# A change to a kernel

A Trainium2 kernel in raw Bass. Each change is traced through the code before it is run; then its result is given, and at the end why.

## The inputs

From the reference program:

~~~python
D_MODEL = 1024
BATCH = 1
SEQ = 256
DEPTH = 2
CHUNK = 64
N_BRANCH = 4
BR_WIDTH = D_MODEL // 4
POOL_WINDOWS = (2, 4, 8, 16)
POOL_GROUPS = len(POOL_WINDOWS)
POOL_GW = BR_WIDTH // POOL_GROUPS
DIFF_HEADS = 4
DIFF_QK_DIM = BR_WIDTH // (2 * DIFF_HEADS)
DIFF_V_DIM = 2 * DIFF_QK_DIM
ROPE_THETA = 10000.0
Q_BLOCK = 128
CONV_WIDTH = 31
SGU_LEN = 128
SGU_GROUPS = 4
SGU_GW = BR_WIDTH // SGU_GROUPS
D_FF = 2816
N_EXPERTS = 8
TOP_K = 2
D_FF_EXPERT = 3584
N_DENSE = (DEPTH + 1) // 2
N_MOE = DEPTH // 2
EPS = 1e-6
NEG_INF = -1e30
IN_A = BR_WIDTH
IN_Q = DIFF_HEADS * 2 * DIFF_QK_DIM
IN_K = DIFF_HEADS * 2 * DIFF_QK_DIM
IN_V = DIFF_HEADS * DIFF_V_DIM
IN_C = 2 * BR_WIDTH
IN_D = 2 * BR_WIDTH
D_IN = IN_A + IN_Q + IN_K + IN_V + IN_C + IN_D
kernel_name = "hybrid_gated_pool_diffattn_conv_sgu_moe"
~~~

The reference program's inputs, by name, type and shape:

~~~text
x: float32 [1, 256, 1024]
norm1_g: float32 [2, 1024]
w_in: float32 [2, 1024, 2048]
w_gate: float32 [2, 1024, 4096]
b_gate: float32 [2, 4096]
w_branch: float32 [2, 4, 256, 1024]
w_out: float32 [2, 1024, 1024]
pool_w: float32 [2, 4, 64, 64]
pool_scale: float32 [2, 256]
attn_qn_g: float32 [2, 32]
attn_kn_g: float32 [2, 32]
lam_q1: float32 [2, 32]
lam_k1: float32 [2, 32]
lam_q2: float32 [2, 32]
lam_k2: float32 [2, 32]
attn_subln_g: float32 [2, 64]
conv_w: float32 [2, 31, 256]
conv_b: float32 [2, 256]
conv_ln_g: float32 [2, 256]
conv_ln_b: float32 [2, 256]
sgu_ln_g: float32 [2, 256]
sgu_ln_b: float32 [2, 256]
sgu_w: float32 [2, 4, 128, 128]
sgu_b: float32 [2, 4, 128]
norm2_g: float32 [2, 1024]
ffn_w1: float32 [1, 1024, 2816]
ffn_w3: float32 [1, 1024, 2816]
ffn_w2: float32 [1, 2816, 1024]
moe_router: float32 [1, 1024, 8]
moe_w1: float32 [1, 8, 1024, 3584]
moe_w3: float32 [1, 8, 1024, 3584]
moe_w2: float32 [1, 8, 3584, 1024]
~~~

## The kernel

This version passes the check below. Parts that the changes do not touch are left out, as marked.

~~~python
import math
from contextlib import ExitStack
import numpy as np
import concourse.bass as bass
from concourse import mybir
F32 = mybir.dt.float32
F32R = mybir.dt.float32r
I32 = mybir.dt.int32
ALU = mybir.AluOpType
ACT = mybir.ActivationFunctionType
AX = mybir.AxisListType.X
P = 128
D = 1024
T = 256
TT = T // P
KT = D // P
# ... lines 17 to 28 left out
FE = 3584
E = 8
US = 256
S_DENSE = FF // US
SLOTS = 3
HI = 3
LO = 3
LO_AHEAD = 2
CAP = 128
MU = 512
S_MOE = FE // MU
STEPS = E * S_MOE
HALF = 1024
AHEAD = 6
SMALL = (1, 3, 5, 7)
HEAD = 2
LEAD = 2
FEW = 64
WHOLE_Q = 2
WHOLE_STEPS = (0, 2, 4, 6)
LAST_Q = 3
FEW_K = 2 * WHOLE_Q - 4
MORE = 8
RAW = MORE + SLOTS - 1
EPS = 1e-6
MASKED = -1e30
SCALE = QK ** -0.5
IN_COL = {"pa": 0, "q": 256, "k": 512, "v": 768, "ca": 1024, "cg": 1280, "du": 1536, "dv": 1792}
IN_ORDER = ["q", "k", "v", "pa", "cg", "ca", "dv", "du"]
TOK_PARTS = ("q", "k", "v", "dv")
BR_ORDER = [0, 3, 2, 1]
PC_BG, PC_PS, PC_CB, PC_CG, PC_CBB, PC_CW = 0, 32, 34, 36, 38, 40
PC = PC_CW + 2 * TAPS
C_ID, C_TRI, C_COS, C_SIN, C_INV, C_IOTA = 0, 128, 256, 288, 320, 832
C_WANT = C_IOTA + 128
C_TOK = C_WANT + 8
C_TIE = C_TOK + TT
C_N = C_TIE + 8
ARENA = 19040
def shape_constants():
    c = np.zeros((P, C_N), np.float32)
    c[:, C_ID:C_ID + P] = np.eye(P, dtype=np.float32)
    c[:, C_TRI:C_TRI + P] = np.triu(np.ones((P, P), np.float32), 1)
    pos = np.arange(T, dtype=np.float32)
    inv = (1.0 / (np.float32(10000.0) ** (np.arange(0, QK, 2, dtype=np.float32) / np.float32(QK)))).astype(np.float32)
    ang = (pos[:, None] * inv[None, :]).astype(np.float32)
    for t in range(TT):
        c[:, C_COS + 16 * t:C_COS + 16 * t + 16] = np.cos(ang[P * t:P * t + P])
        c[:, C_SIN + 16 * t:C_SIN + 16 * t + 16] = np.sin(ang[P * t:P * t + P])
    for g, w in enumerate((2, 4, 8, 16)):
        row = 1.0 / np.minimum(np.arange(T) + 1, w).astype(np.float32)
        c[64 * (g % 2):64 * (g % 2) + 64, C_INV + T * (g // 2):C_INV + T * (g // 2) + T] = row
    c[:, C_IOTA:C_IOTA + P] = np.arange(P)
    for t in range(TT):
        c[:, C_TOK + t] = np.arange(P * t, P * t + P)
    by_count = list(SMALL) + [p for p in range(1, E) if p not in SMALL] + [0]
    c[:, C_TIE:C_TIE + E] = np.arange(E) / 16 + np.where(np.arange(E) == HEAD, 2 * T, 0)
# ... lines 86 to 91 stand in the diff
        self.units, self.index = [], {}
        self.split, self.splits = {}, []
        self.acc_units = 0
    def job(self, key, bank):
        self.jobs[key] = (bank, self.uses[bank])
        self.uses[bank] += 1
    def unit(self, key, used):
        n = len(self.units)
        self.index[key] = n
        self.units.append((key, used))
        if key[0] != "out" or key[2] > 0:
            self.split[n] = len(self.splits)
            self.splits.append(n)
    def acc(self):
        self.acc_units += 1
        return ("acc", self.acc_units)
def make_plan():
    p = Plan()
    for l in range(L):
        p.job(("par", l), 1 + l)
    p.job("gains", 3)
    p.job(("wsT", 0), 0)
    p.job(("wsT", 1), 3)
    def ffn(key, steps):
        for b in range(4):
            p.job(("y", key, b), b)
        for s in range(steps + 1):
            if s < steps:
                for j, w in enumerate(("h1", "h3")):
                    p.job((w, key, s), 4 + 2 * (s % 2) + j)
                    p.unit((w, key, s), ("ready", (w, key, s)))
            if s >= 1:
                p.unit(("w2", key, s - 1), ("ready", ("y", key, 3)) if s == steps else p.acc())
    for l in range(L):
        for j in range(4):
            p.job(("n1", l, j), 4 + j)
        for i, w in enumerate(IN_ORDER):
            p.job((w, l), 4 + i % 4)
            p.unit(("in", l, w), ("ready", (w, l)))
        p.job(("qT", l), 0)
        p.job(("kT", l), 1)
        for g in range(16):
            p.job(("g", l, g), 4 + g % 4)
            p.unit(("gate", l, g), ("ready", ("g", l, g)))
        for qb in (1, 0):
            for b in range(4):
                p.job(("s", l, qb, b), b)
        p.job(("pool", l), 0)
        p.job(("sv", l), 1)
        for b in range(3):
            p.job(("aT", l, b), b)
        p.job(("o", l), 3)
        p.job(("mean", l), 2)
        p.job(("ybT", l), 0)
        p.job(("var", l), 3)
        for i in BR_ORDER:
            for q in range(4):
# ... lines 149 to 154 left out
        if l == 0:
            for j in range(4):
                p.job(("n2", l, j), 4 + j)
# ... lines 158 to 171 left out
LAST = {p: SEQ.index((p, S_MOE - 1)) for p in range(E)}
# ... lines 173 to 191 left out
def trunk_kernel(nc, x, norm1_g, w_in, w_gate, b_gate, w_branch, w_out, pool_w, pool_scale,
# ... lines 193 to 198 left out
    with ExitStack() as ctx:
        def sb(name, shape, dt=F32):
            return ctx.enter_context(nc.sbuf_tensor(name, shape, dt))
        def sem(name):
            return ctx.enter_context(nc.semaphore(name))
        bank = [ctx.enter_context(nc.psum_tensor(f"bank{b}", [P, 512], F32)) for b in range(8)]
# ... lines 205 to 209 left out
        merged = shared8k[:, :].rearrange("p (k t) -> p k t", k=KT)
        h_hi = sb("h_hi", [P, KT, T], F32R)
        h_lo = sb("h_lo", [P, KT, T], F32R)
# ... lines 213 to 228 left out
        gates = mix(4 * KT, T)
# ... lines 230 to 235 left out
        gain_rows = arena[0:2 * KT, 0:L * P].rearrange("r (l p) -> r l p", l=L)
        gains = sb("gains", [P, L, 2, KT])
        par_rows = arena[0:PC, L * P:2 * L * P].rearrange("r (l p) -> r l p", l=L)
        par = sb("par", [P, L, PC])
        router = sb("router", [P, KT, E])
# ... lines 241 to 349 left out
        lg2 = sb("lg2", [P, TT, E])
        diff = sb("diff", [P, TT])
        ed = sb("ed", [P, TT])
        den = sb("den", [P, TT])
        wt1 = sb("wt1", [P, TT])
        wt2 = sb("wt2", [P, TT])
        gate = sb("gate", [P, TT, E + 2])
        loaded = [sem(f"slot{i}_loaded") for i in range(SLOTS)]
        first_loaded = sem("first_loaded")
        first_hi = sem("first_hi")
        first_lo = sem("first_lo")
        raw_loaded = [sem(f"raw{i}_loaded") for i in range(RAW)]
        g_row_loaded = sem("g_row_loaded")
        half_hi_done = sem("half_hi_done")
        half_lo_done = sem("half_lo_done")
        half_used = sem("half_used")
        sil_done = sem("sil_done")
        prod_done = sem("prod_done")
        turned = sem("turned")
        acth_done = sem("acth_done")
        act_done = sem("act_done")
        gathered = sem("gathered")
        hg_hi = sem("hg_hi")
        hg_ready = sem("hg_ready")
        ys_copied = sem("ys_copied")
        x_added = sem("x_added")
        x_stored = sem("x_stored")
        of_token_ready = sem("of_token_ready")
        of_slot_ready = sem("of_slot_ready")
        of_slot_copied = sem("of_slot_copied")
        y_whole = sem("y_whole")
        y_joined = sem("y_joined")
        scattered = sem("scattered")
        xn_stored = sem("xn_stored")
        rows_gathered = [sem(f"rows{i}_gathered") for i in range(2)]
        last_summed = sem("last_summed")
        ready = [sem(f"bank{b}_ready") for b in range(8)]
        drained = [sem(f"bank{b}_drained") for b in range(8)]
        acc_unit_used = sem("acc_unit_used")
        x_loaded = [sem(f"x{t}_loaded") for t in range(TT)]
        ident_ones = sem("ident_ones")
        ident_set = sem("ident_set")
        gains_loaded = sem("gains_loaded")
        const_loaded = sem("const_loaded")
        rows_loaded = sem("rows_loaded")
        bcast_loaded = sem("bcast_loaded")
        ws_loaded = sem("ws_loaded")
        bd_loaded = sem("bd_loaded")
        dve_step = sem("dve_step")
        act_step = sem("act_step")
        pads_zero = sem("pads_zero")
        ones_set = sem("ones_set")
        eps_set = sem("eps_set")
        bd_zero = sem("bd_zero")
        ws_lower = sem("ws_lower")
        x_part = sem("x_part")
        rms_ready = sem("rms_ready")
# ... lines 407 to 412 stand in the diff
        all_lo = sem("all_lo")
        act_ready = sem("act_ready")
        y_hi_ready = sem("y_hi_ready")
        y_ready = sem("y_ready")
        m_hi_ready = sem("m_hi_ready")
        m_ready = sem("m_ready")
        act_hi_dve = sem("act_hi_dve")
        xn_ready = sem("xn_ready")
        qk_squared = sem("qk_squared")
        qk_summed = sem("qk_summed")
        qk_rooted = sem("qk_rooted")
        rot_ready = sem("rot_ready")
        z_shifted = sem("z_shifted")
        z_rooted = sem("z_rooted")
        z_normed = sem("z_normed")
        zu_ready = sem("zu_ready")
        attn_loaded = sem("attn_loaded")
        lam_summed = sem("lam_summed")
        lam_exped = sem("lam_exped")
        nmax_ready = sem("nmax_ready")
        exp_ready = sem("exp_ready")
        a_ready = sem("a_ready")
        o_squared = sem("o_squared")
        o_summed = sem("o_summed")
        o_rooted = sem("o_rooted")
        o_normed = sem("o_normed")
        conv_ready = sem("conv_ready")
        c_shifted = sem("c_shifted")
        c_squared = sem("c_squared")
        c_normed = sem("c_normed")
        yc_ready = sem("yc_ready")
        pooled_ready = sem("pooled_ready")
        merged_ready = sem("merged_ready")
        diff_ready = sem("diff_ready")
        ed_ready = sem("ed_ready")
        weight_step = sem("weight_step")
        order_ready = sem("order_ready")
        perm_ready = sem("perm_ready")
        sent = sem("sent")
        fold_set = sem("fold_set")
        z_copied = sem("z_copied")
        z_folded = sem("z_folded")
        eye_set = sem("eye_set")
        h_few_zero = sem("h_few_zero")
        gate_ready = sem("gate_ready")
        chosen_ready = sem("chosen_ready")
        most_ready = sem("most_ready")
        pick_ready = sem("pick_ready")
        def wait_free(pe, key):
            b, n = plan.jobs[key]
            if n > 0:
                pe.wait_ge(drained[b], n)
        def wait_ready(eng, key):
            b, n = plan.jobs[key]
            eng.wait_ge(ready[b], n + 1)
        def wait_drained(eng, key):
            b, n = plan.jobs[key]
            eng.wait_ge(drained[b], n + 1)
        def bank_of(key):
            return bank[plan.jobs[key][0]]
        def signals(ins, sems, key):
            ins.then_inc(sems[plan.jobs[key][0]], 1)
# ... lines 475 to 515 left out
        def parts(pe, key, pattern, k):
            m = plan.split[plan.index[key]]
            wait_lo(pe, m)
            return (w_hi[:, m % HI, :].rearrange(pattern, k=k), w_lo[:, m % LO, :].rearrange(pattern, k=k))
        def acc_at(key, s):
            return plan.units[plan.index[("w2", key, s)]][1][1]
# ... lines 522 to 542 left out
        def drams(key):
# ... lines 544 to 556 left out
            _, which, s = key
# ... lines 558 to 645 left out
            for dst, src in ((slg[:, :, :], sgu_ln_g), (slb[:, :, :], sgu_ln_b)):
                pool.dma_start(dst, src.partition_broadcast(P)).then_inc(bcast_loaded, 16)
            for g in range(4):
                h = 64 * (g % 2)
                pool.dma_start(sgub[h:h + 64, :, g // 2, :], sgu_b[:, g].partition_broadcast(64)).then_inc(bcast_loaded, 16)
            pool.wait_ge(bd_zero, 1)
            for g in range(4):
                h = 64 * (g % 2)
                pool.dma_start(pool_bd[h:h + 64, :, g // 2, h:h + 64], pool_w[:, g].rearrange("l c d -> c l d")).then_inc(bd_loaded, 16)
            pool.dma_start(router[:, :, :], moe_router[0].rearrange("(k p) e -> p k e", p=P)).then_inc(bcast_loaded, 16)
            pool.wait_ge(ws_loaded, 16 * L)
            for l in range(L):
                pool.affine_select(out=ws[:, l, :, :], in_=ws[:, l, :, :], compare_op=ALU.is_ge, fill=0.0, base=0,
                                   pattern=[[0, 4], [-1, P]], channel_multiplier=1).then_inc(ws_lower, 1)
            def fetch_rows(e):
                rows = FEW if e in SMALL else CAP
                pool.wait_ge(of_slot_copied, e + 1)
                pool.wait_ge(gathered, max(4, 2 * (e - 1)))
                pool.indirect_dma_start(xn[0:rows, e % 2, :], None, xn_rows,
                                        bass.IndirectOffsetOnAxis(ap=slot_token[0:rows, e:e + 1], axis=0)).then_inc(rows_gathered[e % 2], 16)
            pool.wait_ge(x_stored, 16 * TT)
            pool.wait_ge(xn_stored, 16 * TT)
            for e in range(E):
                if e % 2 == 0 and e + 2 < E:
                    fetch_rows(e + 2)
                    fetch_rows(e + 3)
                if e in SMALL:
                    pool.wait_ge(y_joined, e // 2 + 1)
                else:
                    pool.wait_ge(y_whole, e // 2 + 1)
                if e >= 1:
                    pool.wait_ge(scattered, 16 * e)
                slots = slice(0, FEW if e in SMALL else CAP)
                pool.indirect_dma_start(out[0], bass.IndirectOffsetOnAxis(ap=slot_token[slots, e:e + 1], axis=0),
                                        y_slot[e % 2][slots, :], None, compute_op=ALU.add).then_inc(scattered, 16)
            pool.wait_ge(scattered, 16 * E)
        @block.tensor
        def _(pe):
            def transposes(key, pairs):
                wait_free(pe, key)
                for o, i in pairs:
                    n = i.shape[0]
                    last = pe.transpose(o, i, ident[0:n, 0:n])
                signals(last, ready, key)
            def norm_transposes(l, which):
                for t in range(TT):
                    for j in range(4):
                        if j % 2 == 0:
                            pe.wait_ge(xn_ready, 2 * TT * (2 * l + (which == "n2")) + 2 * t + j // 2 + 1)
                        if t == 0:
                            wait_free(pe, (which, l, j))
                        for k in (2 * j, 2 * j + 1):
                            last = pe.transpose(bank_of((which, l, j))[:, T * (k % 2) + P * t:T * (k % 2) + P * t + P],
                                                xn[:, t, P * k:P * k + P], ident)
                        if t == TT - 1:
                            signals(last, ready, (which, l, j))
            def three(out_, a, b, start, stop):
# ... lines 703 to 715 stand in the diff
                signals(last, ready, key)
            def tok_unit(key, ukey, k_guard=None):
                if plan.index[ukey] == 0:
                    w, wl = (part[:, 0, :].rearrange("p (k c) -> p k c", k=KT) for part in (w_hi, w_lo))
                else:
                    w, wl = parts(pe, ukey, "p (k c) -> p k c", KT)
                wait_free(pe, key)
                for t in range(TT):
                    for k in range(KT):
                        if plan.index[ukey] == 0 and t == 0 and k == 0:
# ... lines 726 to 733 stand in the diff
                signals(last, ready, key)
            def acc_unit(ukey, ykey, lhs, first, final):
                whole = ukey[0] == "out" and ukey[2] == 0
                if whole:
                    w = wait_raw(pe, plan.index[ukey]).rearrange("p (k d) -> p k d", k=2)
                else:
                    w, wl = parts(pe, ukey, "p (k d) -> p k d", 2)
                for t in range(TT):
                    for n in range(2):
                        b = 2 * t + n
                        cols = slice(512 * n, 512 * n + 512)
                        if first:
                            wait_free(pe, ("y", ykey, b))
                        for k in range(2):
                            start, stop = first and k == 0, final and k == 1
                            if whole:
                                last = pe.matmul(bank[b][:, :], lhs(k, t), w[:, k, cols], start=start, stop=stop)
                            else:
                                last = three(bank[b][:, :], lhs(k, t), (w[:, k, cols], wl[:, k, cols]), start, stop)
                        if final:
                            signals(last, ready, ("y", ykey, b))
                if not final:
                    last.then_inc(acc_unit_used, 1)
            def ffn(key, steps, k_guard=None):
                for s in range(steps + 1):
                    if s < steps:
                        feat_unit(("h1", key, s), ("h1", key, s), k_guard if s == 0 else None)
                        feat_unit(("h3", key, s), ("h3", key, s), None)
                    if s >= 1:
                        pe.wait_ge(act_ready, s)
                        acc_unit(("w2", key, s - 1), key,
                                 lambda k, t: tuple(a[:, (s - 1) % 2, T * k + P * t:T * k + P * t + P] for a in (act_hi, act_lo)),
                                 s == 1, s == steps)
            def scores(l, qb):
                for b in range(4):
                    wait_free(pe, ("s", l, qb, b))
                keys = P * (qb + 1)
                for c in range(CT):
                    for b in range(4):
                        rows = slice(QK * b, QK * b + QK)
                        last = pe.matmul(bank[b][:, T * c:T * c + keys], qT[rows, c, P * qb:P * qb + P],
                                         kT[rows, c, 0:keys], start=True, stop=True)
                        if c == CT - 1:
                            signals(last, ready, ("s", l, qb, b))
            def turn_rotated(l):
                pe.wait_ge(rot_ready, l + 1)
                for i, dst in enumerate(("qT", "kT")):
                    transposes((dst, l), [(bank_of((dst, l))[:, T * c + P * t:T * c + P * t + P],
                                           rot[:, t, i, P * c:P * c + P]) for c in range(CT) for t in range(TT)])
            def pool_groups(l):
                pe.wait_ge(pooled_ready, l + 1)
                pe.wait_ge(bd_loaded, 16 * 4)
                wait_free(pe, ("pool", l))
                for c in range(CT):
                    last = pe.matmul(bank_of(("pool", l))[:, T * c:T * c + T], pool_bd[:, l, c, :], pooled[:, c, :],
                                     start=True, stop=True)
                signals(last, ready, ("pool", l))
            def mix_positions(l):
# ... lines 792 to 801 left out
                signals(last, ready, ("sv", l))
            def channel_mean(l, key, src):
# ... lines 804 to 806 left out
                signals(last, ready, (key, l))
# ... lines 808 to 813 left out
            def attend(l):
# ... lines 815 to 823 left out
                signals(last, ready, ("o", l))
# ... lines 825 to 852 left out
            def branch(l, n, i):
                pe.wait_ge(y_ready, 4 * l + n + 1)
                w, wl = parts(pe, ("branch", l, i), "p (k d) -> p k d", CT)
                for q in range(4):
# ... lines 857 to 864 left out
                    signals(last, ready, key)
            pe.wait_ge(ident_set, 1)
            pe.wait_ge(gains_loaded, 16 * 2)
            transposes("gains", [(bank_of("gains")[:, 2 * KT * l:2 * KT * l + 2 * KT], gain_rows[:, l, :]) for l in range(L)])
            for _ in range(7):
                pe.transpose(bank_of(("n1", 0, 3))[:, 0:P], ident, ident)
            for l in range(L):
                norm_transposes(l, "n1")
                for i, w in enumerate(IN_ORDER):
                    (tok_unit if w in TOK_PARTS else feat_unit)((w, l), ("in", l, w), ("n1", l) if i == 0 else None)
# ... lines 875 to 899 left out
                if l == 0:
                    norm_transposes(l, "n2")
                    ffn("dense", S_DENSE, k_guard=("n2", 0))
# ... lines 903 to 909 left out
            for t in range(TT):
                for k in range(KT):
                    if k % 4 == 0:
                        wait_drained(pe, ("xT", 2 * t + k // 4))
                    last = pe.matmul(lg[:, t, :], xT[:, t, P * k:P * k + P], router[:, k, :], start=(k == 0), stop=(k == KT - 1))
            signals(last, ready, "logits")
# ... lines 916 to 923 left out
            signals(pe.matmul(full[:, 0:E], ones[:, :], chosen[:, 1, now], start=False, stop=True), ready, "most")
# ... lines 925 to 927 left out
            signals(pe.matmul(spot[:, E:2 * E], ones[:, :], chosen[:, 0, now], start=False, stop=True), ready, "places")
# ... lines 929 to 1113 left out
                            last = pe.transpose(bank[j][:, T * (k % 2) + P * t:T * (k % 2) + P * t + P], xn[:, t, P * k:P * k + P], ident)
                    last.then_inc(all_turned, 1)
                pe.wait_ge(all_lo, 4)
                for i in range(STEPS + 1):
                    if i >= 1:
                        pe.wait_ge(prod_done, i)
                        for t in range(TT):
                            for c in range(4):
                                last = pe.transpose(bank[4 + t][:, P * c:P * c + P], sil[:, t, P * c:P * c + P], ident)
                            if i == 1 and t == 0:
                                last.then_inc(gathered, 2 * E - 2)
                        last.then_inc(turned, 1)
                        pe.wait_ge(act_done, i)
                    if i < STEPS:
                        inner("h1", i, [(tiles[t], 4 + t) for t in range(TT)], int)
                        inner("h3", i, [(tiles[t], 6 + t) for t in range(TT)], int)
                    if i >= 1:
                        if i >= 2:
                            pe.wait_ge(x_added, 4 * (i - 1))
                        outer(i - 1, lambda c: [(act4_hi[:, c, toks], act4_lo[:, c, toks], 2 * t) for t, toks in enumerate(tiles)], int,
                              True, True)
            pe.wait_ge(xn_ready, 2 * TT * 2 * L)
            for c in range(2):
                gather(0, c, 5 + 2 * c)
            pe.wait_ge(most_ready, 1)
            pe.wait_ge(fold_set, 1)
            pe.wait_ge(eye_set, 1)
            most_tokens = pe.value_load(most_i[0:1, 0:1])
            with pe.If(most_tokens < CAP + 1):
                gathered_experts()
            with pe.Else():
                all_tokens()
        @block.scalar
        def _(act_e):
            steps = [0]
            def step(ins):
                steps[0] += 1
                ins.then_inc(act_step, 1)
                act_e.wait_ge(act_step, steps[0])
            fn = act_e.activation
            done = [0]
            def hi_until(m):
                while done[0] <= min(m, n_split - 1):
                    split_hi(done[0])
                    done[0] += 1
            def after(key):
                hi_until(plan.split[plan.index[key]] + HI)
            for c0, src in ((0, norm1_g), (KT, norm2_g)):
                act_e.dma_start(gain_rows[c0:c0 + KT, :, :], src.rearrange("l (k p) -> k l p", p=P)).then_inc(gains_loaded, 16)
            def copy_out(key, dst, func=ACT.Identity, **kw):
                wait_ready(act_e, key)
                signals(fn(dst, bank_of(key)[:, 0:dst.free_size()] if len(dst.shape) == 2 else
                           bank_of(key)[:, 0:dst.shape[1] * dst.shape[2]].rearrange("p (a b) -> p a b", a=dst.shape[1]),
                           func, **kw), drained, key)
            def norm(l, which):
                n = 2 * l + (which == "n2")
                first = {0: ("in", 0, "q"), 1: ("h1", "dense", 0), 2: ("in", 1, "q"), 3: None}[n]
# ... lines 1171 to 1177 stand in the diff
                    if n == 0:
                        act_e.wait_ge(x_loaded[t], 16)
                        step(fn(squares, x_tok[:, t, :], ACT.Square, accum_out=ssq[:, t, 0:1]))
                        fn(rms[:, t:t + 1], ssq[:, t, 0:1], ACT.Sqrt, scale=1.0 / D, bias=eps[:, :]).then_inc(rms_ready, 1)
                        continue
                    for h in range(2):
                        act_e.wait_ge(x_part, 4 * (n - 1) + 2 * t + h + 1)
                        step(fn(squares[:, 512 * h:512 * h + 512], x_tok[:, t, 512 * h:512 * h + 512], ACT.Square,
                                accum_out=ssq[:, t, h:h + 1]))
                        if h == 0:
                            step(fn(rms0[:, t:t + 1], ssq[:, t, 0:1], ACT.Identity, scale=1.0 / D, bias=eps[:, :]))
                        if n == 3 and t == 1 and h == 0:
                            wait_lo(act_e, plan.split[max(u for u in range(len(plan.units)) if u % SLOTS == SLOTS - 1)])
                            copy_out(("xT", 0), xT[:, 0, 0:512], ACT.Copy)
                            copy_out(("xT", 2), xT[:, 1, 0:512], ACT.Copy)
                    fn(rms[:, t:t + 1], ssq[:, t, 1:2], ACT.Sqrt, scale=1.0 / D, bias=rms0[:, t:t + 1]).then_inc(rms_ready, 1)
                if n == 0:
                    split_first_hi()
                    done[0] = 1
                    wait_drained(act_e, "gains")
                else:
                    hi_until(m + 1)
                if n == 3:
                    return
                for j in range(4):
                    if n == 0 and j == 2:
                        split_rest_hi()
                    wait_ready(act_e, (which, l, j))
# ... lines 1206 to 1212 stand in the diff
                    for b in range(4):
                        wait_ready(act_e, ("s", l, 0, b))
                        signals(fn(sc0[:, b::4, :], bank[b][:, :].rearrange("p (c k) -> p c k", c=CT)[:, :, 0:P], ACT.Identity),
                                drained, ("s", l, 0, b))
                if g == 1:
                    wait_ready(act_e, ("pool", l))
                    for c in range(CT):
                        last = fn(yT[0][:, c, :], bank_of(("pool", l))[:, T * c:T * c + T], ACT.Copy,
                                  scale=par[:, l, PC_PS + c:PC_PS + c + 1])
                    signals(last, drained, ("pool", l))
                if g in (2, 3):
                    qb = 3 - g
                    sc = sc1 if qb else sc0
                    act_e.wait_ge(nmax_ready, 2 * l + g - 1)
                    for m in range(MAPS):
                        last = fn(sc[:, m, :], sc[:, m, :], ACT.Exp, scale=SCALE, bias=nmax[:, qb, m:m + 1],
                                  accum_out=esum[:, qb, m:m + 1])
                    last.then_inc(exp_ready, 1)
                if g == 4 and l == 0:
                    act_e.wait_ge(lam_summed, 1)
                    fn(lame[:, :, :], lams[:, :, :], ACT.Exp).then_inc(lam_exped, 1)
                if g == 7:
                    for b in range(3):
                        copy_out(("aT", l, b), aT[:, 4 * b:4 * b + 4, :])
                if g == 9:
                    wait_ready(act_e, ("o", l))
                    fn(osq[:, :, :], bank_of(("o", l))[:, :].rearrange("p (m d) -> p m d", m=MAPS), ACT.Square).then_inc(o_squared, 1)
                    act_e.wait_ge(o_summed, l + 1)
                    fn(orms[:, :], oss[:, :], ACT.Sqrt, scale=1.0 / VD, bias=eps[:, :]).then_inc(o_rooted, 1)
                if g == 12:
                    y_hi(l, 0)
                    y_hi(l, 1)
                    act_e.wait_ge(c_shifted, l + 1)
                    fn(csq[:, :, :], cy[:, :, :], ACT.Square).then_inc(c_squared, 1)
                if g == 13:
                    copy_out(("ybT", l), yT[1][:, :, :])
                    wait_ready(act_e, ("var", l))
                    signals(fn(crms[:, :], bank_of(("var", l))[:, 0:T], ACT.Sqrt, bias=eps[:, :]), drained, ("var", l))
            def ffn(key, nsteps):
                hi_until(plan.split[plan.index[("h1", key, 0)]] + HI - 1)
                for s in range(nsteps + 1):
                    for w in ("h1", "h3", "w2"):
                        ukey = (w, key, s - (w == "w2"))
                        if ukey not in plan.index:
                            continue
                        if w == "h1":
                            wait_ready(act_e, ukey)
                            if s >= 2:
                                act_e.wait_ge(act_ready, s - 1)
                            signals(fn(sil[:, s % 2, :], bank_of(ukey)[:, :], ACT.Silu), drained, ukey)
                        if w == "w2" and s == nsteps:
                            step(fn(rms0[:, 0:1], eps[:, :], ACT.Sqrt))
                            hi_until(plan.split[plan.index[ukey]] + 1)
                        else:
                            after(ukey)
            def y_hi(l, n):
                i = BR_ORDER[n]
# ... lines 1270 to 1280 left out
            def m_hi(l, u):
# ... lines 1282 to 1284 left out
                else:
                    wait_used(act_e, plan.index[("out", l, 1)])
                fn(act_hi[:, (u + 1) % 2, :], merged_of(u), ACT.Copy).then_inc(m_hi_ready, 1)
            act_e.wait_ge(eps_set, 1)
            for l in range(L):
                norm(l, "n1")
                for w in IN_ORDER:
# ... lines 1292 to 1310 left out
                    elif w == "dv":
# ... lines 1312 to 1314 left out
                        signals(last, drained, key)
# ... lines 1316 to 1333 left out
                for g in range(16):
# ... lines 1335 to 1339 left out
                    signals(last, drained, ("g", l, g))
# ... lines 1341 to 1350 left out
                for u in range(1, 4):
                    hi_until(plan.split[plan.index[("out", l, u)]])
                    m_hi(l, u)
                norm(l, "n2")
# ... lines 1355 to 1451 left out
                    turn = 0 if (i == 0 and done == ("h3", 1, 1)) else i + 1 if done == ("w2", 1, 1) else STEPS
                    if turn < STEPS:
                        act_e.wait_ge(turned, turn + 1)
                        for t in range(TT):
                            last = fn(act4_hi[:, :, P * t:P * t + P], bank[4 + t][:, :].rearrange("p (c n) -> p c n", c=4), ACT.Copy)
                        last.then_inc(acth_done, 1)
                    next_hi_all(u)
            act_e.wait_ge(most_ready, 1)
            most_tokens = act_e.value_load(most_i[0:1, 0:1])
            with act_e.If(most_tokens < CAP + 1):
                gathered_experts()
            with act_e.Else():
                all_tokens()
        @block.vector
        def _(dve):
            steps = [0]
            tt, ts, stt = dve.tensor_tensor, dve.tensor_scalar, dve.scalar_tensor_tensor
            def step(ins):
                steps[0] += 1
                ins.then_inc(dve_step, 1)
                dve.wait_ge(dve_step, steps[0])
            lows = [0]
            def lo_until(m):
                while lows[0] <= min(m, n_split - 1):
                    split_lo(lows[0])
                    lows[0] += 1
            def at(key):
                return plan.split[plan.index[key]]
            FIRST = {0: ("in", 0, "q"), 1: ("h1", "dense", 0), 2: ("in", 1, "q")}
            def norm(l, which):
                n = 2 * l + (which == "n2")
                if n == 3:
                    for t in range(TT):
                        key = ("xT", 2 * t + 1)
                        wait_ready(dve, key)
                        signals(dve.tensor_copy(xT[:, t, 512:1024], bank_of(key)[:, :]), drained, key)
                for t in range(TT):
                    dve.wait_ge(rms_ready, TT * n + t + 1)
                    step(dve.reciprocal(rstd[:, t:t + 1], rms[:, t:t + 1]))
                    if n == 3:
                        dve.wait_ge(g_row_loaded, 16)
                    for h in range(2):
                        cols = slice(512 * h, 512 * h + 512)
                        if n == 3:
                            stt(out=xn[:, t, cols], in0=x_tok[:, t, cols], scalar=rstd[:, t:t + 1], in1=g_row[:, cols],
                                op0=ALU.mult, op1=ALU.mult).then_inc(xn_ready, 1)
                        else:
                            ts(xn[:, t, cols], x_tok[:, t, cols], rstd[:, t:t + 1], None, ALU.mult).then_inc(xn_ready, 1)
                if n == 0:
                    wait_ready(dve, "gains")
                    signals(dve.tensor_copy(gains[:, :, :, :].rearrange("p l i k -> p (l i k)"), bank_of("gains")[:, 0:L * 2 * KT]),
                            drained, "gains")
                    wait_drained(dve, "gains")
                    split_first_lo()
                    lows[0] = 1
                if n == 3:
                    return
# ... lines 1509 to 1520 stand in the diff
                for t in range(TT):
                    for n in range(2):
                        k = ("y", key, 2 * t + n)
                        xs = x_tok[:, t, 512 * n:512 * n + 512]
                        wait_ready(dve, k)
                        tt(xs, bank_of(k)[:, :], xs, ALU.add).then_inc(drained[2 * t + n], 1)
                        wait_drained(dve, k)
                        dve.sem_inc(x_part, 1)
            def rope_sums(l):
                dve.wait_ge(qk_squared, l + 1)
                dve.tensor_reduce(qk_ss[:, :], qk_sq[:, :, :], AX, ALU.add).then_inc(qk_summed, 1)
            def rope_scale(l):
                dve.wait_ge(qk_rooted, l + 1)
                step(dve.reciprocal(qk_rstd[:, :], qk_rms[:, :]))
                flat = "p t i (m d) -> p (t i m) d"
                step(tt(qk_raw[:, :, :, :].rearrange(flat, d=QK), qk_raw[:, :, :, :].rearrange(flat, d=QK),
                        qk_rstd[:, :].unsqueeze(2).to_broadcast([P, TT * 2 * MAPS, QK]), ALU.mult))
                for i in range(2):
                    v = qk_raw[:, :, i, :].rearrange("p t (m d) -> p t m d", d=QK)
                    last = tt(v, v, qkg[:, l, i, :].unsqueeze(1).unsqueeze(1).to_broadcast([P, TT, MAPS, QK]), ALU.mult)
                step(last)
            def rope_turn(l, part):
                v = qk_raw[:, :, :, :].rearrange("p t i (m d) -> p t (i m) d", d=QK)
                r = rot[:, :, :, :].rearrange("p t i (m d) -> p t (i m) d", d=QK)
                lo, hi = slice(0, 16), slice(16, 32)
                c = cos.unsqueeze(2).to_broadcast([P, TT, 16, 16])
                s = sin.unsqueeze(2).to_broadcast([P, TT, 16, 16])
                if part == 0:
                    tt(ra[:, :, :, :], v[:, :, :, lo], c, ALU.mult)
                    step(tt(rb[:, :, :, :], v[:, :, :, hi], s, ALU.mult))
                    step(tt(r[:, :, :, lo], ra[:, :, :, :], rb[:, :, :, :], ALU.subtract))
                else:
                    tt(ra[:, :, :, :], v[:, :, :, hi], c, ALU.mult)
                    step(tt(rb[:, :, :, :], v[:, :, :, lo], s, ALU.mult))
                    tt(r[:, :, :, hi], ra[:, :, :, :], rb[:, :, :, :], ALU.add).then_inc(rot_ready, 1)
            def pooling(l):
                now = slice(PPAD, PPAD + T)
                wait_drained(dve, ("pa", l))
                dve.memset(w2s[:, :, 0:PPAD], 0.0)
                step(dve.memset(w4s[:, :, 0:PPAD], 0.0))
                for g, (a, b, back) in enumerate(((w1s, w2s, 1), (w2s, w4s, 2), (w4s, w2s, 4), (w2s, w4s, 8))):
                    rows = slice(64 * (g % 2), 64 * (g % 2) + 64)
                    step(tt(b[:, :, now], a[:, :, now], a[:, :, PPAD - back:PPAD - back + T], ALU.add))
                    step(tt(pooled[rows, g // 2, :], b[rows, g // 2, now], invcnt[rows, g // 2, :], ALU.mult))
                tt(pooled[:, :, :], pooled[:, :, :], w1s[:, :, now], ALU.subtract).then_inc(pooled_ready, 1)
            def lam_sums():
                for l in range(L):
                    step(tt(lamp[:, :, :], lamv[:, l, :, 0, :], lamv[:, l, :, 1, :], ALU.mult))
                    last = dve.tensor_reduce(lams[:, l, :], lamp[:, :, :], AX, ALU.add)
                    if l < L - 1:
                        step(last)
                last.then_inc(lam_summed, 1)
            def z_norm_shift(l):
                wait_drained(dve, ("dv", l))
                step(ts(znm[:, :], zsum[:, :], -1.0 / BR, None, ALU.mult))
                for t in range(TT):
                    last = ts(zv[:, t, :], zv[:, t, :], znm[:, t:t + 1], None, ALU.add)
# ... lines 1578 to 1628 left out
            def gate_positions(l):
# ... lines 1630 to 1634 left out
                signals(tt(yT[3][:, :, :], yT[3][:, :, :], zu[:, :, :], ALU.mult), drained, ("sv", l))
            def conv_shift(l):
# ... lines 1637 to 1641 left out
                dve.sem_inc(drained[plan.jobs[("mean", l)][0]], 1)
# ... lines 1643 to 1656 left out
            def o_norm(l):
# ... lines 1658 to 1660 left out
                signals(tt(o_n[:, :, :], bank_of(("o", l))[:, :].rearrange("p (m d) -> p m d", m=MAPS),
                           orstd[:, :].unsqueeze(2).to_broadcast([P, MAPS, VD]), ALU.mult), drained, ("o", l))
# ... lines 1663 to 1665 left out
            def ffn(key, nsteps):
                for s in range(nsteps + 1):
                    for w in ("h1", "h3", "w2"):
                        ukey = (w, key, s - (w == "w2"))
                        if ukey not in plan.index:
# ... lines 1671 to 1679 left out
                        signals(tt(g, bank_of(ukey)[:, :], g, ALU.mult), drained, ukey)
# ... lines 1681 to 1685 left out
            for l in range(L):
                norm(l, "n1")
# ... lines 1688 to 1703 left out
                signals(tt(u_pad[:, :, PAD:PAD + T], bank_of(("ca", l))[:, :].rearrange("p (c t) -> p c t", c=CT), sig[:, :, :], ALU.mult),
                        drained, ("ca", l))
# ... lines 1706 to 1757 left out
                for n, i in enumerate(BR_ORDER):
# ... lines 1759 to 1761 left out
                    for q in range(4):
# ... lines 1763 to 1765 left out
                        gt = gates[:, KT * i + 2 * q:KT * i + 2 * q + 2, :].rearrange("p k t -> p (k t)")
                        if n == 0:
                            signals(tt(m, bank_of(key)[:, :], gt, ALU.mult), drained, key)
                        else:
                            signals(tt(prod[:, q % 2, :], bank_of(key)[:, :], gt, ALU.mult), drained, key)
# ... lines 1771 to 1781 left out
                else:
                    tt(router[:, :, :], router[:, :, :], gains[:, 1, 1, :].unsqueeze(2).to_broadcast([P, KT, E]), ALU.mult)\
# ... lines 1784 to 1798 left out
                norm(l, "n2")
# ... lines 1800 to 2056 left out
~~~

## The check

Each version is built for the chip and then run in the instruction-level simulator with its race detector on. The run must end, and the outputs must be finite and agree with the reference within bounds. A version can fail by a data race, a semaphore race, a deadlock, NaN or inf, wrong values, a read of memory that it has not written, or a refusal by the build. The simulator fills memory that was never written with NaN and refuses most reads of bytes that still belong to an earlier tile.

## Change 1, to the kernel above

~~~diff
--- before.py
+++ after.py
@@ -86,6 +86,7 @@
     for r, p in enumerate(by_count):
         c[:, C_WANT + p] = r
     return c
+NORMS = [("n1", 0), ("n2", 0), ("n1", 1)]
 class Plan:
     def __init__(self):
         self.jobs, self.uses = {}, [0] * 8
@@ -407,6 +408,7 @@
         hi_ready = [sem(f"w_hi{i}_ready") for i in range(HI)]
         lo_ready = [sem(f"w_lo{i}_ready") for i in range(LO)]
         h_hi_ready = sem("h_hi_ready")
+        h_lo_ready = sem("h_lo_ready")
         router_scaled = sem("router_scaled")
         all_turned = sem("all_turned")
         all_hi = sem("all_hi")
@@ -703,13 +705,18 @@
                 pe.matmul(out_, a[0], b[0], start=start, stop=False)
                 pe.matmul(out_, a[0], b[1], start=False, stop=False)
                 return pe.matmul(out_, a[1], b[0], start=False, stop=stop)
+            def wait_lows(guard, k):
+                if k % 2 == 0:
+                    pe.wait_ge(h_lo_ready, 4 * NORMS.index(guard) + k // 2 + 1)
+                else:
+                    wait_drained(pe, (*guard, k // 2))
             def feat_unit(key, ukey, k_guard=None):
                 w, wl = parts(pe, ukey, "p (k c) -> p k c", KT)
                 wait_free(pe, key)
                 for c in range(2):
                     for k in range(KT):
-                        if k_guard and c == 0 and k % 2 == 0:
-                            wait_drained(pe, (*k_guard, k // 2))
+                        if k_guard and c == 0:
+                            wait_lows(k_guard, k)
                         cols = slice(P * c, P * c + P)
                         last = three(bank_of(key)[:, T * c:T * c + T], (w[:, k, cols], wl[:, k, cols]),
                                      (h_hi[:, k, :], h_lo[:, k, :]), k == 0, k == KT - 1)
@@ -726,8 +733,8 @@
                             pe.wait_ge(first_lo, 1)
                         if plan.index[ukey] == 0 and t == 0 and k == KT // 2:
                             wait_lo(pe, 0)
-                        if k_guard and t == 0 and k % 2 == 0:
-                            wait_drained(pe, (*k_guard, k // 2))
+                        if k_guard and t == 0:
+                            wait_lows(k_guard, k)
                         toks = slice(P * t, P * t + P)
                         last = three(bank_of(key)[:, T * t:T * t + US], (h_hi[:, k, toks], h_lo[:, k, toks]),
                                      (w[:, k, :], wl[:, k, :]), k == 0, k == KT - 1)
@@ -1171,7 +1178,7 @@
                 m = n_split if first is None else plan.split[plan.index[first]]
                 squares = sil[:, :, :].rearrange("p a b -> p (a b)")
                 if n > 0:
-                    hi_until(m)
+                    hi_until(m + (n == 1))
                 if n != 2:
                     step(fn(rms0[:, 0:1], eps[:, :], ACT.Sqrt))
                 for t in range(TT):
@@ -1206,7 +1213,7 @@
                     for k in (2 * j, 2 * j + 1):
                         last = fn(h_hi[:, k, :], bank_of((which, l, j))[:, T * (k % 2):T * (k % 2) + T], ACT.Copy,
                                   scale=gains[:, l, int(which == "n2"), k:k + 1])
-                    last.then_inc(h_hi_ready, 1)
+                        last.then_inc(h_hi_ready, 1)
                 hi_until(m + HI - 1)
             def hooks(l, g):
                 if g == 0:
@@ -1509,12 +1516,15 @@
                 for j in range(4):
                     if n == 0 and j == 2:
                         split_rest_lo()
-                    dve.wait_ge(h_hi_ready, 4 * n + j + 1)
                     for k in (2 * j, 2 * j + 1):
+                        dve.wait_ge(h_hi_ready, KT * n + k + 1)
                         src = bank_of((which, l, j))[:, T * (k % 2):T * (k % 2) + T]
                         last = stt(out=h_lo[:, k, :], in0=src, scalar=gains[:, l, int(which == "n2"), k:k + 1],
                                    in1=h_hi[:, k, :].bitcast(F32), op0=ALU.mult, op1=ALU.subtract)
-                    signals(last, drained, (which, l, j))
+                        if k % 2 == 0:
+                            last.then_inc(h_lo_ready, 1)
+                        else:
+                            signals(last, drained, (which, l, j))
                 if n < 3:
                     lo_until(at(FIRST[n]) + 1)
             def add_y(key):
~~~

### Trace

1. The hunks, in order.
- `NORMS` lists the three norms that feed the PE through `h_hi`/`h_lo`, with indices 0, 1, 2.
- A new semaphore `h_lo_ready`.
- `wait_lows(guard, k)` on the PE: even k waits on `h_lo_ready`, odd k waits on `drained` of job `(*guard, k // 2)`. `feat_unit` calls it for every k when c == 0.
- `tok_unit` does the same when t == 0.
- ScalarE `norm`: `hi_until(m + (n == 1))` issues one more weight split before norm n = 1.
- ScalarE `norm`: `h_hi_ready` is incremented after each k instead of after each pair. Banks 4 to 7, `h_hi`.
- VectorE `norm`: the wait becomes `h_hi_ready >= KT * n + k + 1` per k. An even k increments `h_lo_ready`, an odd k signals `drained`. Banks 4 to 7, `h_hi`, `h_lo`.

2. Counts of `h_hi_ready`. ScalarE now increments once per k, 8 times per norm, for n = 0, 1, 2; n = 3 returns before the loop. The totals are 8, 16, 24. VectorE waits for `8 * n + k + 1`:
- n = 0: k = 0 needs 1, k = 1 needs 2, k = 7 needs 8.
- n = 1: k = 0 needs 9, k = 4 needs 13.
- n = 2: k = 7 needs 24.

The only printed increments come from these ScalarE activations, and the ScalarE queue is strict FIFO, so each value names the copy of the matching k. The read `in1=h_hi[:, k, :]` is ordered after the write of that same k.

3. Counts of `h_lo_ready`. VectorE increments for k = 0, 2, 4, 6, four times per norm. The PE waits for `4 * NORMS.index(guard) + k // 2 + 1`:
- ("n1", 0): 1, 2, 3, 4.
- ("n2", 0), passed as `k_guard=("n2", 0)` to `ffn`: 5 to 8.
- ("n1", 1): 9 to 12.

VectorE runs the norms as n = 0 (n1, 0), n = 1 (n2, 0), n = 2 (n1, 1), the order of `NORMS`. Every guard passed in the printed code is in the list, so `index` does not raise. The highest wait, 12, equals the number of increments.

4. PE reads of `h_hi[:, k]` and `h_lo[:, k]`. For an even k the PE waits on the increment attached to the `stt` that writes `h_lo[:, k]`, and that `stt` waited for the copy into `h_hi[:, k]`. For an odd k, `wait_drained` is met by the `stt` of that k. Each job `(which, l, j)` still gets exactly one `drained` increment, from k = 2j + 1, so the bank counts in `plan.jobs` are unchanged. By the end of c == 0 or t == 0 all eight waits have passed, which covers the later trips.

5. Reuse of the banks by the PE. The first unit writes `bank_of(("q", l))`, bank 4, which also holds job ("n1", l, 0). `wait_free(pe, key)` precedes its matmuls and waits for `drained[4]` to count every earlier job of the bank, including ("n1", l, 0). That increment comes from the `stt` of k = 1, which follows the k = 0 `stt` in the VectorE queue and waited for ScalarE's k = 1 copy. ("h1", "dense", 0) uses bank `4 + 0 + 0` = 4 after ("n2", 0, 0) and is held the same way. The PE never writes a norm bank that is still being read.

6. ScalarE against VectorE on one bank. Job ("n1", l, j) sits in bank `4 + j`, a `[P, 512]` fp32 tensor, which is one 2 KiB bank per partition. k = 2j occupies columns `T * 0` to 256 and k = 2j + 1 columns 256 to 512, on all 128 partitions. Does anything keep the two engines off the bank at the same time?

Before the change, `h_hi_ready` was incremented after the second copy, so VectorE started on bank 4 + j only once ScalarE had finished both halves.

After the change, for n = 0, j = 0:
- ScalarE passes `wait_ready(act_e, (which, l, j))`, reads bank 4 columns 0:256 for k = 0 and increments `h_hi_ready` to 1.
- Its next instruction is the k = 1 `fn`, reading bank 4 columns 256:512, with no wait in front of it.
- VectorE passes `dve.wait_ge(h_hi_ready, 1)` and runs the `stt` with `in0=src`, bank 4 columns 0:256.

ScalarE's k = 1 read waits on nothing that VectorE increments. VectorE's k = 0 read waits only on the k = 0 copy. The two accesses are unordered and both become runnable when the k = 0 copy completes.

The Trainium skill, page "PSUM — Partial Sum Buffer", states that two different engines on one bank and quadrant collide, a ScalarE read with a VectorE read included, even on disjoint columns, and that colliding readers mostly get wrong data. This pair covers all four quadrants of bank 4. It is a PSUM bank conflict.

7. The other trips. j = 1 gives bank 5, with VectorE k = 2 (wait 3) against ScalarE k = 3. At n = 0, j = 2, `split_rest_hi` and `split_rest_lo` come before the pair on their engines but add nothing between the two reads of bank 6. The last case is n = 2, j = 3, bank 7: VectorE k = 6 (wait 23) against ScalarE k = 7. At n = 0 VectorE may arrive late behind `split_first_lo()`, which can hide the overlap in time, but lateness is not an ordering by semaphore. The odd k is safe, since its wait, `8n + 2j + 2`, covers both ScalarE reads. Twelve unordered pairs remain.

8. `hi_until(m + (n == 1))`. For n = 1, m is the split index of ("h1", "dense", 0), and split m + 1 belongs to ("h3", "dense", 0). With `HI = 3`, slot `(m + 1) % 3` was held by split m − 2, an ("out", 0, u) unit that the PE consumes before the norm and without needing it. ScalarE has issued all `m_hi(l, u)` before `norm(l, "n2")`. The waits inside `split_hi` are left out, so this is not settled from the printed lines. The point is reached after the first norm in any case.

9. Forecast. The semaphore counts agree, the PE's reads of `h_hi` and `h_lo` are guarded for every k, and bank reuse is closed by `wait_free`. No operand or engine is new, so a refusal by the build is not expected. The fault is the unordered pair of step 6, which is present in the program on every schedule and first met on bank 4 in norm ("n1", 0). It ranks above the unsettled early split of step 8. The version is expected to fail by a data race, a PSUM bank conflict between ScalarE and VectorE.

Verdict before the run: it fails with a data race (chance of passing: 12 in 100).

### Result

The version failed with a data race.

~~~text
PsumBankConflict: PSUM bank conflict (core 0): DVE READ(bank4) and the earlier Activation READ(bank4) both use PSUM bank 4, partitions 0-31, and nothing orders them: the earlier instruction is Activation instruction #10 and engine DVE is only synchronized with Activation instructions through #9.
Prior Instruction I-22007 : ACT Activation out=[dt.float32r@h_hi_set+256:[[2048, 128], [1, 256]]] in=[dt.float32@bank4_set+256:[[512, 128], [1, 256]], 0, dt.float32@gains_set+1:[[32, 128], [1, 1]], 0] func=ActivationFunctionType.Copy  update:S[h_hi_ready]++1
Current Instruction I-27516 : DVE TensorScalarPtr wait:S[h_hi_ready]>=1 out=[dt.float32r@h_lo_set:[[2048, 128], [1, 256]]] in=[dt.float32@bank4_set:[[512, 128], [1, 256]], dt.float32@gains_set:[[32, 128], [1, 1]], dt.float32@h_hi_set:[[2048, 128], [1, 256]]] op0=AluOpType.mult reverse0=False op1=AluOpType.subtract reverse1=False apply_transpose=False is_tensor_scalar_addr=False is_scalar_tensor_tensor=True is_tensor_tensor_scan=False negate_second_output=False  update:S[h_lo_ready]++1
~~~

## Trying a fix

Step 6 found this. Activation instruction #10 reads `bank4_set+256` (k = 1), while the VectorE read of `bank4_set` waits only for `h_hi_ready` >= 1, which covers instruction #9. The first `stt` must wait for both copies; `h_lo_ready` and the finer PE guards can stay.

~~~diff
--- before.py
+++ after.py
@@ -1517,6 +1517,6 @@
                     if n == 0 and j == 2:
                         split_rest_lo()
+                    dve.wait_ge(h_hi_ready, KT * n + 2 * j + 2)
                     for k in (2 * j, 2 * j + 1):
-                        dve.wait_ge(h_hi_ready, KT * n + k + 1)
                         src = bank_of((which, l, j))[:, T * (k % 2):T * (k % 2) + T]
                         last = stt(out=h_lo[:, k, :], in0=src, scalar=gains[:, l, int(which == "n2"), k:k + 1],
~~~

With `KT * n + 2 * j + 2`, VectorE touches bank 4 + j only after both ScalarE copies, in all twelve pairs. The highest wait is 24, equal to the increments, so no new deadlock follows. The PE still gets even k through `h_lo_ready`. The remaining risks are a left-out reader of `h_hi_ready` and the earlier weight split, whose waits are left out; its slot was last used by an earlier output unit, so a pass is likely. Chance of passing: 87 in 100.

The patched version passed the check.

The run confirms that waiting for both ScalarE copies removes the conflict, and no second fault showed; the patched version was not run on a chip. The patch cures the fault and adds no more order than the bank needs. It gives up VectorE's start after the first copy, so the per-k increments of `h_hi_ready` no longer bring a finer start. The forecast's view of the early split's slot leans partly on left-out lines; that hunk was not tested alone.

## Why change 1 failed

The rule that decides the case is in the Trainium skill, "PSUM — Partial Sum Buffer": PSUM has to be guarded by bank and quadrant, not by address. Before the change, the single increment after both copies kept the engines apart. On a chip the harm comes whenever the two reads overlap: the same page reports a `PSUM_COLLISION` error and mostly wrong data for colliding readers (not run here).

The trace in hindsight. Step 6 decided it, and step 7's odd-k value, `8n + 2j + 2`, is the one that the patched version waits for ahead of both reads. The counts hold on recount: `h_hi_ready` totals 8, 16, 24; `h_lo_ready` waits 1 to 12; 3 norms × 4 banks = 12 unordered pairs. Step 8 rested on the left-out body of `split_hi` and left the point open. The patched version keeps `hi_until(m + (n == 1))` and `wait_lows`, and its passing run met no fault at either. For `wait_lows` that agrees with steps 3 to 5.

To carry over. When a hand-off semaphore between any two of TensorE, ScalarE and VectorE is made finer than one PSUM bank and quadrant, check that the waiting engine cannot start on a bank and quadrant that the other engine is still reading or writing. Disjoint columns and read-only access do not make it safe.
